# A change to a kernel

A Trainium2 kernel in raw Bass. Each change is traced through the code before it is run; then its result is given, and at the end why.

## The inputs

From the reference program:

~~~python
D_MODEL = 1024
BATCH = 1
SEQ = 512
DEPTH = 1
DEC_BATCH = 8
DEC_SEQ = 8
PAST_LEN = 4096
PAGE_SIZE = 128
N_BRANCH = 4
BR_WIDTH = D_MODEL // 2
SGU_GROUPS = 4
SGU_CHUNK = 128
SGU_GDIM = BR_WIDTH // SGU_GROUPS
LRU_HEADS = 4
LRU_HDIM = BR_WIDTH // LRU_HEADS
CONV_W = 4
LRU_C = 8.0
POOL_WINDOWS = (2, 4, 8, 16)
POOL_GROUPS = len(POOL_WINDOWS)
POOL_GDIM = BR_WIDTH // POOL_GROUPS
POOL_BUF = max(POOL_WINDOWS) - 1
HG_HEADS = 4
HG_DK = BR_WIDTH // HG_HEADS
HG_DV = BR_WIDTH // HG_HEADS
HG_CHUNK = 64
N_MEM = 256
X_HEADS = 4
X_HDIM = D_MODEL // X_HEADS
N_EXPERTS = 16
N_GROUPS = 4
EXPERTS_PER_GROUP = N_EXPERTS // N_GROUPS
TOP_K = 2
D_EXPERT = D_MODEL // 2
DN_ALPHA = (2 * DEPTH) ** 0.25
DN_BETA = (8 * DEPTH) ** -0.25
LN_EPS = 1e-5
RMS_EPS = 1e-6
SPLIT_POINTS = tuple(BR_WIDTH * k for k in range(1, 10))
IN_WIDTH = 9 * BR_WIDTH + N_BRANCH * D_MODEL
kernel_name = 'hybrid_gated_sgu_rglru_pool_hgrn2_moe_step'
~~~

The reference program's inputs, by name, type and shape:

~~~text
x_prompt: float32 [1, 512, 1024]
x_sample: float32 [8, 8, 1024]
mem_prompt: float32 [1, 256, 1024]
cache_mem_k: float32 [1, 8, 256, 4, 256]
cache_mem_v: float32 [1, 8, 256, 4, 256]
state_conv: float32 [1, 8, 3, 512]
state_rglru: float32 [1, 8, 512]
state_pool: float32 [1, 8, 15, 512]
state_hgrn: float32 [1, 8, 4, 128, 128]
ln_in_g: float32 [1024]
ln_in_b: float32 [1024]
w_in: float32 [1, 1024, 8704]
b_in: float32 [1, 8704]
sgu_ln_g: float32 [1, 512]
sgu_ln_b: float32 [1, 512]
sgu_w: float32 [1, 4, 128, 128]
sgu_b: float32 [1, 4, 128]
conv_w: float32 [1, 4, 512]
conv_b: float32 [1, 512]
lru_wr: float32 [1, 4, 128, 128]
lru_br: float32 [1, 512]
lru_wi: float32 [1, 4, 128, 128]
lru_bi: float32 [1, 512]
lru_lambda: float32 [1, 512]
pool_w: float32 [1, 4, 128, 128]
pool_b: float32 [1, 512]
pool_scale: float32 [1, 512]
hgrn_lb: float32 [1, 512]
hgrn_norm_g: float32 [1, 128]
w_branch: float32 [1, 4, 512, 1024]
w_out: float32 [1, 1024, 1024]
x_wq: float32 [1, 1024, 1024]
x_wk: float32 [1, 1024, 1024]
x_wv: float32 [1, 1024, 1024]
x_wo: float32 [1, 1024, 1024]
ln_g: float32 [1, 3, 1024]
ln_b: float32 [1, 3, 1024]
router_w: float32 [1024, 16]
router_b: float32 [16]
e_wg: float32 [1, 16, 1024, 512]
e_wu: float32 [1, 16, 1024, 512]
e_wd: float32 [1, 16, 512, 1024]
~~~

## The kernel

This version passes the check below. Parts that the changes do not touch are left out, as marked.

~~~python
from contextlib import ExitStack
import numpy as np
import concourse.bass as bass
from concourse import mybir
F32 = mybir.dt.float32
F32R = mybir.dt.float32r
I32 = mybir.dt.int32
ALU = mybir.AluOpType
ACT = mybir.ActivationFunctionType
AX = mybir.AxisListType.X
D = 1024
W = 512
TP = 512
NSEQ, LSEQ = 8, 8
TS = NSEQ * LSEQ
T = TP + TS
P = 128
KD = D // P
KW = W // P
TILES = [P] * (TP // P) + [TS]
NT = len(TILES)
HALF = T // 2
# ... lines 23 to 25 left out
NE, NG, EPG, DE = 16, 4, 4, 512
ALPHA = 2.0 ** 0.25
LN_EPS, RMS_EPS = 1e-5, 1e-6
# ... lines 29 to 31 left out
LEVELS = (64, 32, 16, 8, 4, 2, 1)
SLOT = 2048
ITEMS = TP // P + NSEQ
PEEL = 4
MOE_T = 24
SPARE = MOE_T - NE
RAW, HIS, LEAD = 10, 5, 4
GU, GV, GY, GX, GC, GQ, GF, GI, GO, GZ = range(10)
PAR_BIN = 0
# ... lines 41 to 45 left out
C_ID, C_ONE, C_TRI, C_STRI, C_MASK = 0, 128, 256, 384, 512
# ... lines 47 to 50 left out
C_N = C_RC + 4 * 16
# ... lines 52 to 76 left out
def psum_schedule():
    uses, count = {}, [0] * 8
    def add(name, bank):
        uses[name] = (bank, count[bank])
        count[bank] += 1
# ... lines 82 to 135 left out
        low(f"att{t}b")
        add(f"zT{t}a", 4 + 2 * t % 3)
        add(f"zT{t}b", 4 + (2 * t + 1) % 3)
# ... lines 139 to 144 stand in the diff
    return uses, merge_base
def query_units():
    return [(c, 2 * m + half) for half in range(2) for c in range(4) for m in range(2)]
def expert_steps():
    steps, pieces = [("x", 0)], []
# ... lines 150 to 171 left out
def mixer_steps():
# ... lines 173 to 177 left out
    for h in range(1, KW):
        at = 15 * h - 13
# ... lines 180 to 182 left out
    weight = {"prep": 5, "keys": 2, "out": 2, "norm": 3}
# ... lines 184 to 299 left out
    slots = [2, RING, RING + 1, RING + 2, 0, 1, 3, RING + 3, 4, 5, 2, 3]
# ... lines 301 to 308 left out
Z_RAW, Z_HI = 4, 3
RING = 6
STEP = 256
def trunk(nc, x_p, x_s, mem, ck, cv, st_conv, st_h, st_pool, st_hg, ln_in_g, ln_in_b, w_in, b_in, sgu_g, sgu_b_ln,
# ... lines 313 to 315 left out
    uses, merge_base = psum_schedule()
    moe_steps, pieces = expert_steps()
# ... lines 318 to 327 left out
    x2_d = nc.dram_tensor("x2_scratch", (T, D), F32, kind="Internal").ap()
    ys_d = nc.dram_tensor("expert_rows", (MOE_T * P, D), F32, kind="Internal").ap()
    with ExitStack() as ctx:
        base = 16512
        def place(name, at, shape, dtype=F32):
            size = int(np.prod(shape[1:]))
            assert base + 4 * (at + size) <= 229344, name
            return nc.alloc_sbuf_tensor_at(name, shape, dtype, offset=base + 4 * at, align_bytes=4)
        def sem(name):
            return ctx.enter_context(nc.semaphore(name))
# ... lines 338 to 360 left out
        lnb = place("lnb", 36864, [P, D])
        s_old = place("s_old", 35840, [P, NSEQ, P])
        s_new = place("s_new", 36864, [P, NSEQ, P])
        cst = place("cst", 37888, [P, C_N])
# ... lines 365 to 402 left out
        small = place("small", 53164, [P, 44])
# ... lines 404 to 426 left out
        xg = place("xg", 10240, [P, 2, D])
        xgT_hi = place("xgT_hi", 12288, [P, KD, P], F32R)
        xgT_lo = place("xgT_lo", 13312, [P, KD, P], F32R)
        y_out = place("y_out", 14336, [P, 2, D])
        hs = place("hs", 16384, [P, DE])
        hT_hi = place("hT_hi", 52160, [P, 4, P], F32R)
# ... lines 433 to 441 stand in the diff
        cols = place("cols", 42424, [P, 12, 20])
        ints = place("ints", 42664, [P, 5, 8], I32)
        eid = place("eid", 42704, [P, SPARE], I32)
        eidf = place("eidf", 42728, [P, SPARE])
# ... lines 446 to 452 stand in the diff
        places = place("places", 30704, [P, P])
        tile_starts = place("tile_starts", 30832, [P, MOE_T])
        tile_numbers = place("tile_numbers", 30856, [P, MOE_T])
        slots = place("slots", 30880, [P, 2 * NT])
        slot_tiles = place("slot_tiles", 30896, [P, 2 * NT])
        tokens = place("tokens", 30912, [P, 2 * NT])
        bank = [ctx.enter_context(nc.psum_tensor(f"bank{b}", [P, 512], F32)) for b in range(8)]
        full = [sem(f"bank{b}_full") for b in range(8)]
        free = [sem(f"bank{b}_free") for b in range(8)]
# ... lines 462 to 464 left out
        def acquire(eng, name):
            b, n = uses[name]
            if n:
                eng.wait_ge(free[b], n)
            return bank[b], full[b]
        def loop_wait(eng, semaphore, value):
            eng.wait_ge(semaphore, value)
            eng.sem_inc(passed, 1)
# ... lines 473 to 501 left out
        def arrived(eng, name):
            b, n = uses[name]
            eng.wait_ge(full[b], n + 1)
            return bank[b], free[b]
# ... lines 506 to 512 left out
        ln_var, ln_std, ln_out = sem("norm_variance"), sem("norm_deviation"), sem("norm_written")
# ... lines 514 to 548 left out
        x2_stored, rt_landed, rt_logit, rt_chosen, rt_slots, rt_eid = (
            sem("x2_stored"), sem("router_inputs_landed"), sem("router_scores"), sem("experts_chosen"),
            sem("slots_written"), sem("tile_experts"))
        hot_ready, xg_landed = sem("slot_table_one_hots"), [sem("rows0_gathered"), sem("rows1_gathered")]
        ys_stored, ya_landed = [sem("expert_rows0_stored"), sem("expert_rows1_stored")], [sem(f"later_rows{t}_gathered") for t in range(NT)]
        w_landed = [sem(f"expert_weights{k}_landed") for k in range(RAW)]
        count_ready = sem("count_constants_ready")
        w_hi_done, w_lo_done, w_first = sem("expert_weights_hi"), sem("expert_weights_lo"), sem("first_halves_used")
        x_hi_out, h_hi_out = sem("expert_rows_hi"), sem("hidden_rows_hi")
        spare_landed, spare_rows, spare_stored = sem("spare_weights_landed"), sem("spare_rows_gathered"), sem("spare_rows_stored")
        def piece_used(eng, n):
            kind, e, part = pieces[n]
            if kind == "d" or part:
                b, use = uses[{"g": f"eG{e}", "u": f"eU{e}", "d": f"eY{chr(39) * part}{e}"}[kind]]
                eng.wait_ge(full[b], use + 1)
# ... lines 564 to 574 stand in the diff
        rows_filled = sem("unused_tiles_filled")
        PAR_LOADS, RAW_LOADS, SMALL_LOADS = 9, 4 + NSEQ, 3
        block = ctx.enter_context(nc.Block())
        @block.sync
        def _(sp):
            def load_x(t):
                src = x_p[0, P * t:P * t + P, :] if t < NT - 1 else x_s.rearrange("b t d -> (b t) d")
                sp.dma_start(x_tok[0:TILES[t], t, :], src).then_inc(x_in[t], 16)
            def slot_free(n):
                if chunks[n][3]:
                    b, use = uses[chunks[n][3]]
                    sp.wait_ge(full[b], use + 1)
            def load(n, parts):
                slot_free(n)
                for dst, src in parts:
                    sp.dma_start(dst, src).then_inc(landed[chunks[n][1]], 16)
# ... lines 591 to 594 left out
            for n, name in enumerate(z_chunks):
                if 1 <= n <= 3:
                    load_x(n)
                if n >= Z_RAW:
                    b, use = uses[z_last[z_chunks[n - Z_RAW]]]
# ... lines 600 to 611 left out
            def merge_load(wait, i, d):
                if isinstance(i, int) and 8 * i + d < 2:
                    b, use = uses[f"v{NT - 1}_{d}"]
# ... lines 615 to 635 left out
            def store_rows(e):
                for name in (f"eY{e}", f"eY'{e}"):
                    b, use = uses[name]
                    sp.wait_ge(free[b], use + 1)
                sp.dma_start(ys_d[P * e:P * e + P, :], y_out[:, e % 2, :]).then_inc(ys_stored[e % 2], 16)
            for n, (kind, e, part) in enumerate(pieces):
                if n >= RAW:
                    piece_used(sp, n - RAW)
                elif n < 4:
                    b, use = uses[f"O{ITEMS - 1}"]
                    sp.wait_ge(full[b], use + 1)
                else:
                    b, use = uses[f"att{NT - 1}b"]
                    sp.wait_ge(full[b], use + 1)
                sp.dma_start(w_raw[n % RAW][:], piece_source(kind, e, part)).then_inc(w_landed[n % RAW], 16)
# ... lines 651 to 664 stand in the diff
                    with sp.If(used > i):
                        b, use = uses[f"eY'{NE + i - 1}"]
                        sp.wait_ge(full[b], use + 1)
                        e = sp.value_load(eid[0:1, i:i + 1], min_val=0, max_val=NE - 1)
                        for k in range(6):
                            if k >= 4:
                                src = e_wd[0, bass.ds(e, 1), :, 512 * (k % 2):512 * (k % 2) + 512].rearrange("a (k p) n -> p (a k) n", p=P)
                            else:
                                w = (e_wg, e_wu)[k // 2][0, bass.ds(e, 1)].rearrange("a (p k) n -> p (a k) n", p=P)
                                src = w[:, 4 * (k % 2):4 * (k % 2) + 4, :]
                            sp.dma_start(w_raw[k][:], src).then_inc(spare_landed, 16)
# ... lines 676 to 682 stand in the diff
                dst = y_p[0, P * t:P * t + P, :] if t < NT - 1 else y_s.rearrange("b t d -> (b t) d")
                sp.dma_start(dst, x_tok[0:TILES[t], t, :]).then_inc(y_stored, 16)
            sp.wait_ge(y_stored, 16 * NT)
        @block.scalar
        def _(act):
            seen = [0]
            def link(ins):
                seen[0] += 1
                ins.then_inc(act_step, 1)
                act.wait_ge(act_step, seen[0])
            def copy_out(name, dst, cols, rows=P):
                ps, fr = arrived(act, name)
                act.activation(dst, ps[0:rows, cols[0]:cols[1]] if len(dst.shape) == 2 else
                               ps[0:rows, cols[0]:cols[1]].rearrange("p (a b) -> p a b", a=dst.shape[1]),
                               ACT.Copy).then_inc(fr, 1)
            act.dma_start(lng[:], ln_in_g.unsqueeze(0).broadcast_to([P, D])).then_inc(ld_first, 16)
            act.dma_start(lnb[:], ln_in_b.unsqueeze(0).broadcast_to([P, D])).then_inc(ld_first, 16)
            act.dma_start(cst[:, C_ID:C_ID + P], cst_in[:, C_ID:C_ID + P]).then_inc(ld_cst, 16)
# ... lines 701 to 705 left out
            def z_out(step):
# ... lines 707 to 714 left out
                col = {"u": GU, "yg": GY, "xb": GX, "c": GC, "q": GQ, "f": GF, "go": GO}[g] * KW + j
                b = pc[:, col:col + 1]
                fn = {"yg": ACT.Gelu_apprx_tanh, "q": ACT.Silu, "go": ACT.Silu}.get(g, ACT.Identity)
                at = half * HALF
                if g == "xb":
                    if half == 0:
                        act.activation(xpad[:, j, 3:3 + HALF], ps[:, 0:HALF], fn, bias=b).then_inc(fr, 1)
                    else:
                        act.activation(xpad[:, j, 3 + HALF:3 + TP], ps[:, 0:PH], fn, bias=b)
                        dst = xpad[:, j, 3 + TP:].rearrange("p (b t) -> p b t", b=NSEQ)[:, :, 3:]
# ... lines 725 to 732 left out
            def released(eng, name):
                b, n = uses[name]
                eng.wait_ge(free[b], n + 1)
# ... lines 736 to 978 left out
            act.activation(count_cst[:, 1, :], cst[:, C_ONE:C_ONE + P], ACT.Copy).then_inc(count_ready, 1)
# ... lines 980 to 991 left out
            act.activation(rsc[0:TS, 0, NE * (NT - 1):], ps[0:TS, NE * (NT - 1):NE * NT], ACT.Sigmoid).then_inc(fr, 1)
            weights_hi(1)
            weights_hi(2)
            weights_hi(3)
            act.wait_ge(x2_stored, 16 * NT)
# ... lines 997 to 1002 stand in the diff
                    b, use = uses[f"eH{e - 1}"]
                    act.wait_ge(full[b], use + 1)
                act.activation(hs[:], ps[:, :], ACT.Silu).then_inc(fr, 1)
            for what, n in moe_steps:
                if what == "w":
                    kind, e, part = pieces[n]
                    if n + LEAD < len(pieces):
                        weights_hi(n + LEAD)
                    if (kind, e, part) == ("g", 0, 1):
                        gated(0)
                    if kind == "d":
# ... lines 1014 to 1019 stand in the diff
                        ps, _ = arrived(act, f"eX{chr(39) * s}{n}")
                        act.activation(xgT_hi[:, 4 * s:4 * s + 4, :], ps[:, :].rearrange("p (a b) -> p a b", a=4),
                                       ACT.Copy).then_inc(x_hi_out, 1)
                else:
                    ps, _ = arrived(act, f"eH{n}")
                    act.activation(hT_hi[:], ps[:, :].rearrange("p (a b) -> p a b", a=4), ACT.Copy).then_inc(h_hi_out, 1)
# ... lines 1026 to 1028 left out
            with act.If(used > 0):
                for i in range(SPARE):
                    with act.If(used > i):
                        copy_out(f"eX{NE + i}", spare_xT[:, 0:4, :], (0, 512))
# ... lines 1033 to 1049 stand in the diff
                link(act.activation(sums[:, 1:2], sums[:, 1:2], ACT.Copy, scale=-1.0 / D))
                link(act.activation(mean, sums[:, 0:1], ACT.Identity, bias=sums[:, 1:2], scale=-1.0 / D))
                for s in range(2):
                    link(act.activation(spare, bank[sum_banks[t][s]][0:rows, :], ACT.Square, bias=mean, accum_out=squares[:, s:s + 1]))
                link(act.activation(squares[:, 1:2], squares[:, 1:2], ACT.Identity, bias=small[0:rows, 37:38], scale=1.0 / D))
                act.activation(std, squares[:, 0:1], ACT.Sqrt, bias=squares[:, 1:2], scale=1.0 / D).then_inc(act_mean, 1)
            for t in range(NT):
# ... lines 1057 to 1065 stand in the diff
            def mm(out, lhsT, rhs, start, stop):
                return pe.matmul(out, lhsT, rhs, start=start, stop=stop)
            def three(out, x_hi, x_lo, w_hi, w_lo, start, stop):
                mm(out, x_hi, w_hi, start, False)
                mm(out, x_hi, w_lo, False, False)
                return mm(out, x_lo, w_hi, False, stop)
            def released(name):
                b, n = uses[name]
                pe.wait_ge(free[b], n + 1)
# ... lines 1075 to 1471 left out
            router(NT - 1).then_inc(full[uses["rt"][0]], 1)
            pe.wait_ge(rt_chosen, 1)
            pe.wait_ge(count_ready, 1)
# ... lines 1475 to 1479 left out
            mm(ps[:, NE * NT:NE * (NT + 1)], count_cst[0:TS, 1, :], chosen_r[0:TS, NE * (NT - 1):NE * NT], False, True).then_inc(fu, 1)
            pe.wait_ge(hot_ready, 1)
            ps, fu = acquire(pe, "tab")
            for j in range(2 * NT):
# ... lines 1484 to 1495 stand in the diff
                pe.wait_ge(free[b], use + 1)
                ps, fu = acquire(pe, f"eH{t}")
                for e in range(4):
                    m = pe.transpose(ps[:, P * e:P * e + P], hs[:, P * e:P * e + P], ident)
                m.then_inc(fu, 1)
# ... lines 1501 to 1508 stand in the diff
                    pe.wait_ge(w_lo_done, n + 1)
                    hi, lo = w_hi[n % HIS], w_lo[n % RAW]
                    if kind == "d":
# ... lines 1512 to 1525 left out
                    m.then_inc(fu if part else w_first, 1)
            used = tiles_used(pe)
            with pe.If(used > 0):
                for i in range(SPARE):
# ... lines 1530 to 1536 stand in the diff
                        for g, name in enumerate(("eG", "eU")):
                            ps, fu = acquire(pe, f"{name}{t}")
                            for k in range(KD):
                                m = mm(ps[:, :], spare_xT[:, k, :], w_raw[2 * g + k // 4][:, k % 4, :], k == 0, k == KD - 1)
# ... lines 1541 to 1543 left out
                        for s in range(2):
                            ps, fu = acquire(pe, f"eY{chr(39) * s}{t}")
                            for k in range(KW):
                                m = mm(ps[:, :], spare_hT[:, k, :], w_raw[4 + s][:, k, :], k == 0, k == KW - 1)
                            m.then_inc(fu, 1)
# ... lines 1549 to 1578 stand in the diff
            def link(ins):
                seen[0] += 1
                ins.then_inc(dve_step, 1)
                dve.wait_ge(dve_step, seen[0])
            def released(name):
                b, n = uses[name]
                dve.wait_ge(free[b], n + 1)
            n_ln = [0]
            def norm_stats(x, rows):
                o = 16 * (n_ln[0] % 2)
                size = x.shape[-1]
                pieces = size // 512
                for k in range(pieces):
                    ins = dve.bn_stats(small[0:rows, o + 6 * k:o + 6 * k + 6], x[:, 512 * k:512 * k + 512])
                    link(ins)
                link(dve.bn_aggr(small[0:rows, o + 12:o + 14], small[0:rows, o:o + 6 * pieces]))
                dve.tensor_scalar(small[0:rows, o + 14:o + 15], small[0:rows, o + 13:o + 14], LN_EPS, None,
                                  ALU.add).then_inc(ln_var, 1)
# ... lines 1597 to 1926 left out
            def tile_of(t):
                return x_tok[0:TILES[t], t, :]
# ... lines 1929 to 2080 left out
            dve.tensor_copy(table[:, 0:MOE_T], ps[:, 0:MOE_T]).then_inc(fr, 1)
# ... lines 2082 to 2088 left out
            link(dve.tensor_tensor(arr["weight"], arr["score"], arr["chosen"], ALU.mult))
# ... lines 2090 to 2096 left out
            link(dve.tensor_reduce(col["wa"][:, 0:NT], by(arr["scratch"], NE), AX, ALU.add))
            link(dve.tensor_tensor(arr["scratch"], arr["combine"], arr["scratch"], ALU.subtract))
            link(dve.tensor_reduce(col["wb"][:, 0:NT], by(arr["scratch"], NE), AX, ALU.add))
# ... lines 2100 to 2111 stand in the diff
                    if n + LEAD < len(pieces):
# ... lines 2113 to 2127 stand in the diff
                        dve.wait_ge(x_hi_out, 2 * n + s + 1)
# ... lines 2129 to 2138 stand in the diff
                    with dve.If(used > i):
                        ps, fr = arrived(dve, f"eX'{NE + i}")
# ... lines 2141 to 2188 stand in the diff
            def link(ins):
                rounded[0] += 1
                ins.then_inc(pool_step, 1)
                pool.wait_ge(pool_step, rounded[0])
            def rows_of(ap):
                return ap.unsqueeze(0).broadcast_to([P, ap.shape[0]])
            def load_rows(dst, src, s=None):
                pool.dma_start(dst, rows_of(src)).then_inc(s or ld_rows, 16)
            pool.memset(raw_sb[0:TS], 0.0).then_inc(zeroed, 1)
# ... lines 2198 to 2201 left out
            at = 0
            for src in (b_in_rows, conv_w[0].rearrange("k (c p) -> (k c) p", p=P),
                        *(v.rearrange("a (c p) -> (a c) p", p=P) for v in (conv_b, lru_br, lru_bi, lru_lam, pool_b, pool_s)),
                        norm_g):
                pool.dma_start(par[at:at + src.shape[0], :], src).then_inc(ld_par, 16)
# ... lines 2207 to 2214 left out
            def released(name):
                b, n = uses[name]
                pool.wait_ge(free[b], n + 1)
# ... lines 2218 to 2361 left out
            def load_memory(n, values):
                item = loads[n]
                kset = attention_item(item)[2]
                if (n, values) in q_before:
                    b, use = uses[q_before[n, values]]
                    pool.wait_ge(full[b], use + 1)
                if n >= 3 - values:
                    before = loads[n - 2] if n > 2 else 3
                    b, use = uses[("O3b" if before == 3 else f"O{before}") if values else f"KT{loads[n - 3]}_3"]
# ... lines 2371 to 2375 left out
                dst, landed_kv = ((kv_k, k_landed), (kv_v, v_landed))[values]
                pool.dma_start(dst[kset][:], src.rearrange("(m p) h d -> p m (h d)", p=P)).then_inc(landed_kv[kset], 16)
            for c in range(2):
# ... lines 2379 to 2382 left out
                for k in range(KD):
                    ins = pool.tensor_copy(wx_hi[c][:, k], raw[:, k])
                link(ins)
                for k in range(KD):
                    ins = pool.tensor_tensor(wx_lo[c][:, k], raw[:, k], wx_hi[c][:, k].bitcast(F32), ALU.subtract)
                ins.then_inc(wq_lo_done, 1)
# ... lines 2389 to 2402 left out
            link(pool.memset(table[:, MOE_T:], 0))
            for t in range(NT):
                pool.wait_ge(ln_out, 2 * NT + t + 1)
                pool.dma_start(x2_d[P * t:P * t + TILES[t], :], x_tok[0:TILES[t], t, :]).then_inc(x2_stored, 16)
# ... lines 2407 to 2469 stand in the diff
        "state_hgrn", "ln_in_g", "ln_in_b", "w_in", "b_in", "sgu_ln_g", "sgu_ln_b", "sgu_w", "sgu_b", "conv_w", "conv_b",
        "lru_wr", "lru_br", "lru_wi", "lru_bi", "lru_lambda", "pool_w", "pool_b", "pool_scale", "hgrn_norm_g",
# ... lines 2472 to 2493 left out
~~~

## The check

Each version is built for the chip and then run in the instruction-level simulator with its race detector on. The run must end, and the outputs must be finite and agree with the reference within bounds. A version can fail by a data race, a semaphore race, a deadlock, NaN or inf, wrong values, a read of memory that it has not written, or a refusal by the build. The simulator fills memory that was never written with NaN and refuses most reads of bytes that still belong to an earlier tile.

## Change 1, to the kernel above

~~~diff
--- before.py
+++ after.py
@@ -139,6 +139,8 @@
     add("rt", 7)
     add("pos", 4)
     add("tab", 5)
+    for name, b in (("oh0", 6), ("oh1", 7), ("oh2", 4), ("sw", 7)):
+        add(name, b)
     for t in range(MOE_T):
         for name, b in (("eG", 0), ("eU", 1), ("eX", 2), ("eX'", 3), ("eH", 4), ("eY", 5), ("eY'", 6)):
             add(f"{name}{t}", b)
@@ -433,9 +435,20 @@
         hT_lo = place("hT_lo", 30976, [P, 4, P], F32R)
         spare_xT = place("spare_xT", 12288, [P, KD, P])
         spare_hT = place("spare_hT", 52160, [P, 4, P])
-        ya = [place(f"ya{t}", at, [P, D]) for t, at in enumerate((49088, 50112, 51136, 11264, 40640))]
+        ya = [place(f"ya{t}", at, [P, D]) for t, at in enumerate((49088, 50112, 51136, 29184, 40640))]
         yb = [place(f"yb{t}", 25088 + D * t if t < NT - 1 else 48064, [P, D]) for t in range(NT)]
-        pair_diag = place("pair_diag", 29184, [P, 1 + 2 * NT, P])
+        y_hi_last = place("last_rows_hi", 14336, [P, 2, D], F32R)
+        y_lo_last = place("last_rows_lo", 10240, [P, 2, D], F32R)
+        spare_xg = place("spare_xg", 0, [P, D])
+        spare_y = place("spare_y", 1024, [P, D])
+        picks = place("last_tiles_picked", 14336, [P, 2 * NT, 2, P], F32R)
+        hot_last = place("last_tiles_one_hot", 38400, [P, 2 * T], F32R)
+        hot_col = place("hot_col", 39680, [P, 2 * NT, MOE_T], F32R)
+        w_split = place("pair_weights_split", 39920, [P, 2, 2, NT], F32R)
+        w_last = place("last_tiles_weights", 39940, [P, 2 * NT, 4], F32R)
+        slot_w = place("slot_weights", 39980, [P, 4])
+        w_rows = place("pair_weights", 39984, [P, 2, 2 * NT])
+        fin = place("final_statistics", 40520, [P, NT, 16])
         rsc = place("rsc", 40640, [P, 17, NT * NE])
         c2 = place("c2", 42000, [P, C2_N])
         rbias = place("rbias", 42408, [P, NE])
@@ -446,7 +459,6 @@
         used_tiles = place("used_tiles", 42816, [P, 1], I32)
         table = place("table", 42752, [P, MOE_T + 2], I32)
         hot_row = place("hot_row", 29184, [P, 2 * NT, P], F32R)
-        hot_col = place("hot_col", 30464, [P, 2 * NT, MOE_T], F32R)
         hot_scratch = place("hot_scratch", 30464, [P, 2 * NT, MOE_T])
         count_cst = place("count_constants", 30976, [P, 2, P], F32R)
         chosen_r = place("chosen_r", 31232, [P, NE * (NT + 1)], F32R)
@@ -564,11 +576,11 @@
             else:
                 eng.wait_ge(w_first, sum(1 for k, _, p in pieces[:n + 1] if k != "d" and p == 0))
         yb_landed = [sem(f"earlier_rows{t}_gathered") for t in range(NT)]
-        diag_ready, sum_full, sum_free = sem("pair_diagonals"), sem("expert_sums_full"), sem("expert_sums_free")
+        slot_weighted, sum_full, sum_free = sem("slot_weights"), sem("expert_sums_full"), sem("expert_sums_free")
         BY_ACT = (1, 3, 4)
         act_mean = sem("final_means")
         rows_scaled, terms_added = sem("token_rows_scaled"), sem("ready_by_vector")
-        FIRST_PASS = P * (NE - 3)
+        STORED = P * (NE - 2)
         last_written, y_stored = sem("last_norm_written"), sem("y_stored")
         sum_banks = [(0, 1), (2, 3), (4, 7), (5, 6), (0, 1)]
         ld_first = sem("first_norm_rows_landed")
@@ -651,14 +663,7 @@
                 before = n - RAW - 3
                 if before >= 0 and pieces[before][0] == "d" and pieces[before][2] == 1:
                     store_rows(pieces[before][1])
-            for e in range(NE - 3, NE - 1):
-                store_rows(e)
-            e = NE - 1
-            for s, name in enumerate((f"eY{e}", f"eY'{e}")):
-                b, use = uses[name]
-                sp.wait_ge(free[b], use + 1)
-                half = slice(512 * s, 512 * s + 512)
-                sp.dma_start(ys_d[P * e:P * e + P, half], y_out[:, e % 2, half]).then_inc(ys_stored[e % 2], 16)
+            store_rows(NE - 3)
             used = tiles_used(sp)
             with sp.If(used > 0):
                 for i in range(SPARE):
@@ -676,7 +681,7 @@
                         for name in (f"eY{NE + i}", f"eY'{NE + i}"):
                             b, use = uses[name]
                             sp.wait_ge(free[b], use + 1)
-                        sp.dma_start(ys_d[P * (NE + i):P * (NE + i) + P, :], y_out[:, 0, :]).then_inc(spare_stored, 16)
+                        sp.dma_start(ys_d[P * (NE + i):P * (NE + i) + P, :], spare_y[:]).then_inc(spare_stored, 16)
                     sp.sem_inc(passed, 1)
             for t in range(NT):
                 sp.wait_ge(last_written, t + 1)
@@ -997,6 +1002,16 @@
             for t in range(NT):
                 rows = x_tok[0:TILES[t], t, :]
                 act.activation(rows, rows, ACT.Copy, scale=ALPHA).then_inc(rows_scaled, 1)
+            act.wait_ge(hot_ready, 1)
+            for j in range(2 * NT):
+                for k in range(2):
+                    ins = act.activation(picks[:, j, k, :], cst[:, C_ID:C_ID + P], ACT.Copy,
+                                         scale=hot_scratch[:, j, NE - 2 + k:NE - 1 + k])
+            ins.then_inc(count_ready, 1)
+            for n in range(3):
+                size = 512 if n < 2 else 2 * TS
+                ps, fr = arrived(act, f"oh{n}")
+                act.activation(hot_last[:, 512 * n:512 * n + size], ps[:, 0:size], ACT.Copy).then_inc(fr, 1)
             def gated(e):
                 ps, fr = arrived(act, f"eG{e}")
                 if e:
@@ -1014,6 +1029,11 @@
                         ps, fr = arrived(act, f"eY{chr(39) * part}{e}")
                         if e >= 2 and part == 0:
                             act.wait_ge(ys_stored[e % 2], 16 * (e // 2))
+                        if e >= NE - 2:
+                            act.wait_ge(slot_weighted, 2)
+                            act.activation(y_hi_last[:, e - NE + 2, 512 * part:512 * part + 512], ps[:, :], ACT.Copy,
+                                           scale=slot_w[:, e - NE + 2:e - NE + 3]).then_inc(x_hi_out, 1)
+                            continue
                         act.activation(y_out[:, e % 2, 512 * part:512 * part + 512], ps[:, :], ACT.Copy).then_inc(fr, 1)
                 elif what == "x":
                     for s in range(2):
@@ -1033,17 +1053,14 @@
                         gated(NE + i)
                         copy_out(f"eH{NE + i}", spare_hT[:], (0, 512))
                         ps, fr = arrived(act, f"eY{NE + i}")
-                        act.wait_ge(ys_stored[0], 16 * (NE // 2))
                         if i:
                             act.wait_ge(spare_stored, 16 * i)
-                        act.activation(y_out[:, 0, 0:512], ps[:, :], ACT.Copy).then_inc(fr, 1)
+                        act.activation(spare_y[:, 0:512], ps[:, :], ACT.Copy).then_inc(fr, 1)
                     act.sem_inc(passed, 1)
             def act_statistics(t):
-                rows, o = TILES[t], 16 * (t % 2)
-                sums, mean, squares, std = (small[0:rows, o + a:o + b] for a, b in ((0, 2), (12, 13), (4, 6), (15, 16)))
+                rows = TILES[t]
+                sums, mean, squares, std = (fin[0:rows, t, a:b] for a, b in ((0, 2), (12, 13), (4, 6), (15, 16)))
                 spare = hs[0:rows, :]
-                if t > 1:
-                    act.wait_ge(last_written, t - 1)
                 for s in range(2):
                     act.wait_ge(sum_full, 2 * t + s + 1)
                     link(act.activation(spare, bank[sum_banks[t][s]][0:rows, :], ACT.Copy, accum_out=sums[:, s:s + 1]))
@@ -1057,9 +1074,9 @@
                 if t in BY_ACT:
                     act_statistics(t)
                 else:
-                    rows, o = TILES[t], 16 * (t % 2)
+                    rows = TILES[t]
                     act.wait_ge(ln_var, n_ln + 2 * NT + sum(1 for u in range(t) if u not in BY_ACT) + 1)
-                    act.activation(small[0:rows, o + 15:o + 16], small[0:rows, o + 14:o + 15], ACT.Sqrt).then_inc(ln_std, 1)
+                    act.activation(fin[0:rows, t, 15:16], fin[0:rows, t, 14:15], ACT.Sqrt).then_inc(ln_std, 1)
         @block.tensor
         def _(pe):
             ident = cst[:, C_ID:C_ID + P]
@@ -1484,12 +1501,29 @@
                 rows = TILES[j % NT]
                 m = mm(ps[:, 0:MOE_T], hot_row[0:rows, j, :], hot_col[0:rows, j, :], j == 0, j == 2 * NT - 1)
             m.then_inc(fu, 1)
-            def turn_gathered(t, u):
+            pe.wait_ge(count_ready, 2)
+            for t in range(NT):
+                rows = TILES[t]
+                if t % 2 == 0:
+                    ps, fu = acquire(pe, f"oh{t // 2}")
+                for j in (t, t + NT):
+                    m = mm(ps[:, 256 * (t % 2):256 * (t % 2) + 2 * rows].rearrange("p (k r) -> p k r", k=2), hot_row[0:rows, j, :],
+                           picks[0:rows, j, :, 0:rows], j == t, j != t)
+                if t % 2 or t == NT - 1:
+                    m.then_inc(fu, 1)
+            def last_weights():
+                pe.wait_ge(slot_weighted, 1)
+                ps, fu = acquire(pe, "sw")
+                for j in range(2 * NT):
+                    rows = TILES[j % NT]
+                    m = mm(ps[:, 0:4], hot_row[0:rows, j, :], w_last[0:rows, j, :], j == 0, j == 2 * NT - 1)
+                m.then_inc(fu, 1)
+            def turn_gathered(t, source):
                 for s in range(2):
                     ps, fu = acquire(pe, f"eX{chr(39) * s}{t}")
                     for e in range(4):
                         c = 4 * s + e
-                        m = pe.transpose(ps[:, P * e:P * e + P], xg[:, u, c:D:KD], ident)
+                        m = pe.transpose(ps[:, P * e:P * e + P], source[:, c:D:KD], ident)
                     m.then_inc(fu, 1)
             def turn_hidden(t):
                 b, use = uses[f"eU{t}"]
@@ -1501,8 +1535,10 @@
             for what, n in moe_steps:
                 if what == "x":
                     pe.wait_ge(xg_landed[n % 2], 16 * (n // 2 + 1))
-                    turn_gathered(n, n % 2)
+                    turn_gathered(n, xg[:, n % 2])
                 elif what == "h":
+                    if n == 0:
+                        last_weights()
                     turn_hidden(n)
                 else:
                     kind, e, part = pieces[n]
@@ -1530,7 +1566,7 @@
                     t = NE + i
                     with pe.If(used > i):
                         pe.wait_ge(spare_rows, 16 * (i + 1))
-                        turn_gathered(t, 0)
+                        turn_gathered(t, spare_xg)
                         released(f"eX{t}")
                         released(f"eX'{t}")
                         pe.wait_ge(spare_landed, 96 * (i + 1))
@@ -1549,30 +1585,33 @@
                         released(f"eY{t}")
                         released(f"eY'{t}")
                     pe.sem_inc(passed, 1)
+                pe.wait_ge(terms_added, 4 * NT + 2)
             def summed(t, s, weights, rows_of_pair, start, stop):
                 rows = TILES[t]
-                return mm(bank[sum_banks[t][s]][0:rows, :], weights[0:rows, 0:rows],
-                          rows_of_pair[0:rows, 512 * s:512 * s + 512], start, stop)
-            def first_terms(t):
-                if t == 3:
-                    released(f"eY{NE - 1}")
-                    released(f"eY'{NE - 1}")
+                depth = P if not start else rows
+                return mm(bank[sum_banks[t][s]][0:rows, :], weights[0:depth, 0:rows],
+                          rows_of_pair[0:depth, 512 * s:512 * s + 512], start, stop)
+            def last_terms(t):
+                rows = TILES[t]
                 if t == 4:
                     pe.wait_ge(sum_free, 1)
                 pe.wait_ge(terms_added, NT + 2 + t + 1)
                 for s in range(2):
                     summed(t, s, cst[:, C_ID:C_ID + P], x_tok[:, t, :], True, False)
-            for t in range(3):
-                first_terms(t)
-            pe.wait_ge(diag_ready, NT)
+                for s in range(2):
+                    for k in range(2):
+                        hot = hot_last[:, 256 * t + rows * k:256 * t + rows * k + rows]
+                        summed(t, s, hot, y_hi_last[:, k, :], False, False)
+                        m = summed(t, s, hot, y_lo_last[:, k, :], False, k == 1)
+                    m.then_inc(sum_full, 1)
+            released("sw")
+            for n in range(3):
+                released(f"oh{n}")
+            for e in (NE - 2, NE - 1):
+                released(f"eY{e}")
+                released(f"eY'{e}")
             for t in range(NT):
-                if t == NT - 1:
-                    first_terms(t)
-                pe.wait_ge(ya_landed[t], 32)
-                for s in range(2):
-                    summed(t, s, pair_diag[:, t, :], ya[t][:], False, True).then_inc(sum_full, 1)
-                if t == 0:
-                    first_terms(3)
+                last_terms(t)
         @block.vector
         def _(dve):
             seen = [0]
@@ -2100,12 +2139,32 @@
             link(dve.tensor_scalar(slots[:], slots[:], -1.0, None, ALU.add))
             dve.tensor_copy(ints[:, 0, 0:NT], slots[:, 0:NT])
             dve.tensor_copy(ints[:, 1, 0:NT], slots[:, NT:]).then_inc(rt_slots, 1)
+            pair_w = cols[:, 9:11, 0:NT]
+            by_pair = slots[:].rearrange("p (a t) -> p a t", a=2)
+            dve.scalar_tensor_tensor(w_rows[:, 0].rearrange("p (a t) -> p a t", a=2), by_pair, float(STORED), pair_w, ALU.is_lt, ALU.mult)
+            dve.scalar_tensor_tensor(w_rows[:, 1].rearrange("p (a t) -> p a t", a=2), by_pair, float(P * NE), pair_w, ALU.is_ge, ALU.mult)
+            link(dve.tensor_copy(w_split[:, 0], pair_w))
+            link(dve.tensor_tensor(w_split[:, 1], pair_w, w_split[:, 0].bitcast(F32), ALU.subtract))
+            picked = hot_scratch[:, :, NE - 2:NE]
+            for k in range(2):
+                w = w_split[:, k].rearrange("p a t -> p (a t)").bitcast(F32)
+                ins = dve.tensor_tensor(w_last[:, :, 2 * k:2 * k + 2], picked, w.unsqueeze(2).to_broadcast([P, 2 * NT, 2]), ALU.mult)
+            ins.then_inc(slot_weighted, 1)
             weights_lo(3)
             dve.wait_ge(x2_stored, 16 * NT)
             def times_up(t):
                 ps, fr = arrived(dve, f"eU{t}")
                 released(f"eG{t}")
                 dve.tensor_tensor(hs[:], hs[:], ps[:, :], ALU.mult).then_inc(fr, 1)
+            def add_rows(t, y, weight):
+                rows, x = TILES[t], tile_of(t)
+                return dve.scalar_tensor_tensor(x, y[0:rows, :], weight[0:rows], x, ALU.mult, ALU.add)
+            def stored_terms(t):
+                dve.wait_ge(rows_scaled, t + 1)
+                dve.wait_ge(ya_landed[t], 16)
+                link(add_rows(t, ya[t], w_rows[:, 0, t:t + 1]))
+                dve.wait_ge(yb_landed[t], 16)
+                add_rows(t, yb[t], w_rows[:, 0, NT + t:NT + t + 1]).then_inc(terms_added, 1)
             for what, n in moe_steps:
                 if what == "w":
                     kind, e, part = pieces[n]
@@ -2113,15 +2172,19 @@
                         weights_lo(n + LEAD)
                     if (kind, part) == ("u", 1):
                         times_up(e)
-                    if kind == "d" and part:
-                        if e < NT:
-                            ident = cst[:, C_ID:C_ID + P]
-                            dve.tensor_scalar(pair_diag[:, e, :], ident, col["wa"][:, e:e + 1], None, ALU.mult).then_inc(diag_ready, 1)
-                            if e == 0:
-                                link(dve.tensor_scalar(slot_tiles[:], slots[:], float(FIRST_PASS), float(P * 4 * NE), ALU.is_lt, ALU.mult))
-                                link(dve.tensor_tensor(slots[:], slots[:], slot_tiles[:], ALU.add))
-                                dve.tensor_copy(ints[:, 2, 0:NT], slots[:, 0:NT])
-                                dve.tensor_copy(ints[:, 3, 0:NT], slots[:, NT:]).then_inc(rt_slots, 1)
+                        if e == NE - 1:
+                            stored_terms(0)
+                    if kind == "d" and e >= NE - 2:
+                        k, half = e - NE + 2, slice(512 * part, 512 * part + 512)
+                        ps, fr = arrived(dve, f"eY{chr(39) * part}{e}")
+                        dve.wait_ge(x_hi_out, 2 * NE + 2 * k + part + 1)
+                        dve.scalar_tensor_tensor(y_lo_last[:, k, half], ps[:, :], slot_w[:, k:k + 1], y_hi_last[:, k, half].bitcast(F32),
+                                                 ALU.mult, ALU.subtract).then_inc(fr, 1)
+                    if (kind, e, part) == ("d", 0, 1):
+                        link(dve.tensor_scalar(slot_tiles[:], slots[:], float(P * NE), float(P * 4 * NE), ALU.is_lt, ALU.mult))
+                        link(dve.tensor_tensor(slots[:], slots[:], slot_tiles[:], ALU.add))
+                        dve.tensor_copy(ints[:, 2, 0:NT], slots[:, 0:NT])
+                        dve.tensor_copy(ints[:, 3, 0:NT], slots[:, NT:]).then_inc(rt_slots, 1)
                 elif what == "x":
                     for s in range(2):
                         ps, fr = arrived(dve, f"eX{chr(39) * s}{n}")
@@ -2129,10 +2192,21 @@
                         dve.tensor_tensor(xgT_lo[:, 4 * s:4 * s + 4, :], ps[:, :].rearrange("p (a b) -> p a b", a=4),
                                           xgT_hi[:, 4 * s:4 * s + 4, :].bitcast(F32), ALU.subtract).then_inc(fr, 1)
                 else:
+                    if n == 0:
+                        ps, fr = arrived(dve, "sw")
+                        link(dve.tensor_copy(slot_w[:, 2:4], ps[:, 2:4]))
+                        dve.tensor_tensor(slot_w[:, 0:2], ps[:, 0:2], slot_w[:, 2:4], ALU.add).then_inc(fr, 1)
+                        dve.wait_ge(fr, uses["sw"][1] + 1)
+                        dve.sem_inc(slot_weighted, 1)
                     ps, fr = arrived(dve, f"eH{n}")
                     dve.wait_ge(h_hi_out, n + 1)
                     dve.tensor_tensor(hT_lo[:], ps[:, :].rearrange("p (a b) -> p a b", a=4), hT_hi[:].bitcast(F32),
                                       ALU.subtract).then_inc(fr, 1)
+                    if n == NE - 1:
+                        stored_terms(1)
+                        stored_terms(2)
+            stored_terms(3)
+            stored_terms(4)
             used = tiles_used(dve)
             with dve.If(used > 0):
                 for i in range(SPARE):
@@ -2141,48 +2215,44 @@
                         dve.tensor_copy(spare_xT[:, 4:8, :], ps[:, :].rearrange("p (a b) -> p a b", a=4)).then_inc(fr, 1)
                         times_up(NE + i)
                         ps, fr = arrived(dve, f"eY'{NE + i}")
-                        dve.wait_ge(ys_stored[0], 16 * (NE // 2))
                         if i:
                             dve.wait_ge(spare_stored, 16 * i)
-                        dve.tensor_copy(y_out[:, 0, 512:1024], ps[:, :]).then_inc(fr, 1)
+                        dve.tensor_copy(spare_y[:, 512:1024], ps[:, :]).then_inc(fr, 1)
                     dve.sem_inc(passed, 1)
+                dve.wait_ge(terms_added, 2 * NT + 2)
                 for t in range(NT):
-                    dve.wait_ge(yb_landed[t], 48)
-            def earlier_term(t):
-                rows = TILES[t]
-                dve.wait_ge(yb_landed[t], 32)
-                x = tile_of(t)
-                dve.scalar_tensor_tensor(x, yb[t][0:rows, :], col["wb"][0:rows, t:t + 1], x, ALU.mult, ALU.add).then_inc(terms_added, 1)
-            dve.wait_ge(rows_scaled, NT)
-            for t in range(NT):
-                earlier_term(t)
+                    dve.wait_ge(ya_landed[t], 32)
+                    add_rows(t, ya[t], w_rows[:, 1, t:t + 1]).then_inc(terms_added, 1)
+                    dve.wait_ge(yb_landed[t], 32)
+                    dve.wait_ge(terms_added, 2 * NT + 3 + 2 * t)
+                    add_rows(t, yb[t], w_rows[:, 1, NT + t:NT + t + 1]).then_inc(terms_added, 1)
             dve.wait_ge(ld_rows, 144)
             first = n_ln[0]
             for t in range(NT + 1):
                 if t < NT and t not in BY_ACT:
-                    rows, o = TILES[t], 16 * (t % 2)
+                    rows = TILES[t]
+                    f = fin[0:rows, t]
                     for s in range(2):
                         dve.wait_ge(sum_full, 2 * t + s + 1)
-                        link(dve.bn_stats(small[0:rows, o + 6 * s:o + 6 * s + 6], bank[sum_banks[t][s]][0:rows, :]))
-                    link(dve.bn_aggr(small[0:rows, o + 12:o + 14], small[0:rows, o:o + 12]))
-                    dve.tensor_scalar(small[0:rows, o + 14:o + 15], small[0:rows, o + 13:o + 14], LN_EPS, None,
-                                      ALU.add).then_inc(ln_var, 1)
+                        link(dve.bn_stats(f[:, 6 * s:6 * s + 6], bank[sum_banks[t][s]][0:rows, :]))
+                    link(dve.bn_aggr(f[:, 12:14], f[:, 0:12]))
+                    dve.tensor_scalar(f[:, 14:15], f[:, 13:14], LN_EPS, None, ALU.add).then_inc(ln_var, 1)
                     n_ln[0] += 1
                 if t:
                     u, rows, x = t - 1, TILES[t - 1], tile_of(t - 1)
-                    o = 16 * (u % 2)
+                    f = fin[0:rows, u]
                     if u in BY_ACT:
                         dve.wait_ge(act_mean, sum(1 for v in BY_ACT if v <= u))
                     for s in range(2):
                         half = slice(512 * s, 512 * s + 512)
-                        ins = dve.scalar_tensor_tensor(x[:, half], bank[sum_banks[u][s]][0:rows, :], small[0:rows, o + 12:o + 13],
+                        ins = dve.scalar_tensor_tensor(x[:, half], bank[sum_banks[u][s]][0:rows, :], f[:, 12:13],
                                                        lng[0:rows, half], ALU.add if u in BY_ACT else ALU.subtract, ALU.mult)
                     ins.then_inc(sum_free, 1)
                     dve.wait_ge(sum_free, t)
                     if u not in BY_ACT:
                         dve.wait_ge(ln_std, first + sum(1 for v in range(t) if v not in BY_ACT))
-                    link(dve.reciprocal(small[0:rows, o + 14:o + 15], small[0:rows, o + 15:o + 16]))
-                    dve.scalar_tensor_tensor(x, x, small[0:rows, o + 14:o + 15], lnb[0:rows], ALU.mult, ALU.add).then_inc(last_written, 1)
+                    link(dve.reciprocal(f[:, 14:15], f[:, 15:16]))
+                    dve.scalar_tensor_tensor(x, x, f[:, 14:15], lnb[0:rows], ALU.mult, ALU.add).then_inc(last_written, 1)
         @block.gpsimd
         def _(pool):
             rounded = [0]
@@ -2407,63 +2477,48 @@
             pool.wait_ge(ln_out, 3 * NT)
             load_rows(lng[:], ln_g[0, 2])
             load_rows(lnb[:], ln_b[0, 2])
-            def gather(t, u):
-                return pool.indirect_dma_start(xg[:, u, :], None, x2_d, bass.IndirectOffsetOnAxis(ap=table[:, t:t + 1], axis=0))
+            def gather(t, dst):
+                return pool.indirect_dma_start(dst[:], None, x2_d, bass.IndirectOffsetOnAxis(ap=table[:, t:t + 1], axis=0))
             released("tab")
             pool.wait_ge(x2_stored, 16 * NT)
             for e in range(2):
-                gather(e, e).then_inc(xg_landed[e], 16)
+                gather(e, xg[:, e, :]).then_inc(xg_landed[e], 16)
             for what, n in moe_steps:
                 if what == "x" and n + 2 < NE:
                     b, use = uses[f"eX'{n}"]
                     pool.wait_ge(full[b], use + 1)
-                    gather(n + 2, n % 2).then_inc(xg_landed[n % 2], 16)
+                    gather(n + 2, xg[:, n % 2, :]).then_inc(xg_landed[n % 2], 16)
             def gather_pairs(t, y, k, end):
                 rows = TILES[t]
                 return pool.indirect_dma_start(y[0:rows, :], None, ys_d[0:end], bass.IndirectOffsetOnAxis(ap=ints[0:rows, k, t:t + 1], axis=0),
                                                bounds_check=end - 1, oob_is_err=False)
-            ALL = P * MOE_T
-            pool.wait_ge(rt_slots, 2)
-            pool.wait_ge(ys_stored[0], 16 * (NE // 2 - 1))
-            pool.wait_ge(ys_stored[1], 16 * (NE // 2 - 2))
-            gather_pairs(4, ya[4], 0, FIRST_PASS).then_inc(ya_landed[4], 16)
-            b, use = uses[f"eX'{NE - 1}"]
-            pool.wait_ge(full[b], use + 1)
-            gather_pairs(3, ya[3], 0, FIRST_PASS).then_inc(ya_landed[3], 16)
-            piece_used(pool, pieces.index(("d", NE - 3, 0)))
-            for t in range(2):
-                gather_pairs(t, yb[t], 1, FIRST_PASS).then_inc(yb_landed[t], 16)
+            pool.wait_ge(rt_slots, 1)
+            for k in range(2):
+                pool.wait_ge(ys_stored[k], 16 * (NE // 2 - 1))
             piece_used(pool, pieces.index(("d", NE - 3, 1)))
-            for t in range(2, 4):
-                gather_pairs(t, yb[t], 1, FIRST_PASS).then_inc(yb_landed[t], 16)
-            piece_used(pool, pieces.index(("g", NE - 1, 0)))
-            gather_pairs(4, yb[4], 1, FIRST_PASS).then_inc(yb_landed[4], 16)
-            gather_pairs(0, ya[0], 0, FIRST_PASS).then_inc(ya_landed[0], 16)
-            piece_used(pool, pieces.index(("g", NE - 1, 1)))
-            for t in (1, 2):
-                gather_pairs(t, ya[t], 0, FIRST_PASS).then_inc(ya_landed[t], 16)
-            pool.wait_ge(ys_stored[1], 16 * (NE // 2 - 1))
-            pool.wait_ge(ys_stored[0], 16 * (NE // 2))
+            for k in range(2):
+                piece_used(pool, pieces.index(("g", NE - 1, k)))
+            released("sw")
             for t in range(NT):
-                pool.wait_ge(yb_landed[t], 16)
-                gather_pairs(t, yb[t], 3, P * (NE - 1)).then_inc(yb_landed[t], 16)
+                gather_pairs(t, ya[t], 0, STORED).then_inc(ya_landed[t], 16)
+                gather_pairs(t, yb[t], 1, STORED).then_inc(yb_landed[t], 16)
             used = tiles_used(pool)
             with pool.If(used > 0):
+                pool.wait_ge(rt_slots, 2)
                 for i in range(SPARE):
                     with pool.If(used > i):
                         b, use = uses[f"eX'{NE + i - 1}"]
                         pool.wait_ge(full[b], use + 1)
-                        gather(NE + i, 0).then_inc(spare_rows, 16)
+                        piece_used(pool, pieces.index(("d", NE - 1, 1)))
+                        gather(NE + i, spare_xg).then_inc(spare_rows, 16)
                         pool.wait_ge(spare_stored, 16 * (i + 1))
                     pool.sem_inc(passed, 1)
-                pool.wait_ge(ys_stored[1], 16 * (NE // 2 + 1))
+                pool.wait_ge(terms_added, 2 * NT + 2)
                 for t in range(NT):
-                    pool.wait_ge(yb_landed[t], 32)
-                    gather_pairs(t, yb[t], 1, ALL).then_inc(yb_landed[t], 16)
-            pool.wait_ge(ys_stored[1], 16 * (NE // 2 + 1))
-            for t in range(NT):
-                pool.wait_ge(ya_landed[t], 16)
-                gather_pairs(t, ya[t], 2, ALL).then_inc(ya_landed[t], 16)
+                    pool.wait_ge(ya_landed[t], 16)
+                    gather_pairs(t, ya[t], 2, P * MOE_T).then_inc(ya_landed[t], 16)
+                    pool.wait_ge(yb_landed[t], 16)
+                    gather_pairs(t, yb[t], 3, P * MOE_T).then_inc(yb_landed[t], 16)
             pool.wait_ge(out_stored, 16 * 7)
             pool.wait_ge(hg_stored, 32 * KW)
 _INS = ["x_prompt", "x_sample", "mem_prompt", "cache_mem_k", "cache_mem_v", "state_conv", "state_rglru", "state_pool",
~~~

### Trace

1. Hunks in diff order.
   - Schedule: adds `oh0` (bank 6), `oh1` (7), `oh2` (4), `sw` (7).
   - Placement: moves `ya[3]` and `hot_col`; adds `last_rows_hi/lo`, `spare_xg/y`, `picks`, `hot_last`, `w_split`, `w_last`, `slot_w`, `w_rows`, `fin`. `pair_diag` goes.
   - Semaphores: `diag_ready` becomes `slot_weighted`; `STORED` = 1792.
   - Sync: experts 14 and 15 are no longer stored; spare rows leave from `spare_y`.
   - Scalar: builds `picks`, `hot_last`, `y_hi_last`; its statistics move to `fin`.
   - Tensor: `oh` and `sw` groups; last sums from one-hots.
   - Vector: weights, `stored_terms`, `y_lo_last`, spare terms.
   - GpSimd: one gather per pair list, plus one under `used > 0`.

2. Placement, in words. `hot_last` 38400 + 1152 = 39552. `hot_col` 39680 + 240 = 39920, `w_split` to 39940, `w_last` to 39980, `slot_w` to 39984, `w_rows` to 40004. `fin` 40520 + 80 = 40600, below `rsc` at 40640. `cst` column 512 is word 38400, so the identity, ones and both triangles survive. The mask constants beyond it lie where `hot_last` is written; their last readers are left out.

3. `picks` is 10·2·128 = 2560 words, 14336 to 16896, so it covers `y_out` and `hs` (16384 to 16896). Can `gated(0)` overwrite it early? Scalar first runs `arrived(act, "oh2")`, and `oh2` becomes full only after the last `picks` matmul. Scalar's later `hs` and `y_out` writes follow on the same in-order engine.

4. `count_ready` now reaches 2. Scalar increments it on the last of 20 copies; Tensor waits for 1 earlier and 2 before `oh0`. Scalar needs only `x2_stored` and `hot_ready`, both available without the `oh` groups. `tab` is issued before that wait, so no circle forms.

5. `oh` layout. For t=0, columns 0..255 of bank 6; t=1, 256..511; t=4, bank 4 columns 0..127. The second group's start clears bits over the bank, but the first group is complete and its data stays. Copies of 512, 512, 128 give `256 * t`, matching `last_terms`; for t=4, k=1 the slice is 1088..1152. Operands are both F32R, and the output has at most 256 columns. `hot_scratch` no longer shares bytes with `hot_col`, so it can keep the indicator; the Vector lines filling both are left out.

6. Slot weights. `w_last` holds hi in columns 0:2 and lo in 2:4; `sw` gathers them. Vector copies `ps[:, 2:4]`, links, then adds with one PSUM input. Is `slot_weighted` = 2 raised by a sequencer increment before the add lands? `dve.wait_ge(fr, uses["sw"][1] + 1)` stands between them. The first increment was already consumed by Tensor before `sw`, so the order is fixed. Bank 7 passes from `oh1` to `sw` through `acquire`.

7. Experts 14 and 15. For e=14, Scalar waits `ys_stored[0]` ≥ 112, seven stores (0..12), before `y_hi_last[:, 0]` replaces `y_out` slot 0. For e=15 it waits `ys_stored[1]` ≥ 112, stores 1..13. `x_hi_out` is 32 after the x steps; the new waits are 33, 34, 35, 36, one per half. Only Vector frees the bank, once per half, after Scalar's read, so neither the count nor the bank conflicts. `y_lo_last` covers `xg`, last read for x15, whose transposes Vector has seen full.

8. Gathers. `ys_d[0:1792]` is 14 tiles; both parity waits at 112 cover all 14 with full counts. `ya[3]` (29184 to 30208) covers `hot_row`; does Tensor still read it? `released("sw")` closes this, since `sw` is the last group to use `hot_row`. `ya[4]` covers `rsc`, whose weights were taken into `w_rows` and `w_last` by then. The other buffers keep the four `piece_used` waits of the removed code.

9. Rows with slot ≥ 1792 are skipped by the bounds check, and `ya` keeps older bytes there. Zero times NaN would be NaN. The bytes are used expert weights (the `piece_used` pairs point at weight slots), the one-hots, and router arrays. These are finite data as far as printed; whether every `rsc` word under `ya[4]` was written is in left-out lines.

10. Could `stored_terms(0)` inside `("u", 1)` of e=15 hang? It needs store 13, thus Scalar's copies of `eY13`, and piece `g15`. The four `piece_used` names fit an order in which d13 and g15 precede u15; the order itself is left out. Vector issues `weights_lo(n + LEAD)` before this wait, so Tensor is not starved. Sync's last load needs only a piece ten back, then `store_rows(NE - 3)`. No edge returns to Vector.

11. `terms_added`. Its base is 7, as the earlier wait `NT + 2 + t + 1` showed with one increment per tile. Stored terms bring it to 12; the spare branch brings 22 = 4·NT+2, which Tensor awaits inside its `If`. For t=0, `yb` waits 13, reached by the `ya` add. The two stored adds to one row block are joined by `link`.

12. Coverage of pairs: slot < 1792 by `w_rows[:, 0]`, 1792..2047 by the one-hots, ≥ 2048 by `w_rows[:, 1]`. `ints` rows 2 and 3 push slots < 2048 out of bounds. GpSimd waits `terms_added` ≥ 12 before refilling, so Vector's reads are over. No pair is counted twice.

13. Spares: `spare_xg` and `spare_y` lie at 0 and 1024. The gather waits for the last piece, and `spare_y` is written after `eY16`. The region's owner is left out; were it one of `w_raw[0..5]`, spare weights would collide, but nothing printed says so.

14. Final sums. `last_terms` starts after `sw`, the three `oh`, and `eY`/`eY'` of 14 and 15 are released. Contraction depth is `rows` for the start matmul and 128 for the one-hots. t=4 reuses banks 0 and 1 after `sum_free` ≥ 1. `fin` gives each tile its own 16 words, which makes the removed `last_written` wait needless.

15. Operand legality: scales are [P,1] fp32 columns and Vector inputs start at partition 0. GpSimd touches no PSUM. The Trainium skill gives ScalarE per-partition scale operands.

16. Weighing: no printed line yields a certain fault. The riskiest access is `picks` over `hs` and `y_out`, closed by `arrived(act, f"oh{n}")`; next are the stale `ya` rows under zero weight, whose full history is unseen. The forecast is a pass.

Verdict before the run: it passes the check (chance of passing: 75 in 100).

### Result

The version passed the check. It also gave the right result on a Trainium2 chip.

## Why change 1 passed

A near version deadlocked:

~~~text
DeadlockException: Deadlock detected!
simulate(): machine quiescent with 8 timeline(s) still parked — deadlock:
  Core 0: DVE waits for an instruction of its own.
  The program has branches, so an instruction said to be still to come may never run.
  Core 0: DVE is stuck at I-15101 (EventSemaphore, just before kernel.py:2237): vector_step (Sem146) is 265 and must be >= 275. DVE I-15102 (BNStats, kernel.py:2237) would add 1, but comes 1 instruction after this wait, on the same engine; 9 more instructions would add to it.
[cut]
~~~

From that version to this one:

~~~diff
--- before.py
+++ after.py
@@ -1586,5 +1586,5 @@
                         released(f"eY'{t}")
                     pe.sem_inc(passed, 1)
-                pe.wait_ge(terms_added, 2 * NT + 3)
+                pe.wait_ge(terms_added, 4 * NT + 2)
             def summed(t, s, weights, rows_of_pair, start, stop):
                 rows = TILES[t]
@@ -2223,8 +2223,8 @@
                 for t in range(NT):
                     dve.wait_ge(ya_landed[t], 32)
-                    link(add_rows(t, ya[t], w_rows[:, 1, t:t + 1]))
+                    add_rows(t, ya[t], w_rows[:, 1, t:t + 1]).then_inc(terms_added, 1)
                     dve.wait_ge(yb_landed[t], 32)
-                    link(add_rows(t, yb[t], w_rows[:, 1, NT + t:NT + t + 1]))
-                dve.sem_inc(terms_added, 1)
+                    dve.wait_ge(terms_added, 2 * NT + 3 + 2 * t)
+                    add_rows(t, yb[t], w_rows[:, 1, NT + t:NT + t + 1]).then_inc(terms_added, 1)
             dve.wait_ge(ld_rows, 144)
             first = n_ln[0]
~~~

The fragile place is Vector's `with dve.If(used > 0):` block. `link` counts in Python while the kernel is built, but `dve_step` rises only when the instruction runs. Every later `link` waits for the Python count.

The near version called `link` twice per tile inside that block. With NT = 5 that adds 10 to the count. If the block is skipped, `vector_step` stays 10 short. The message shows exactly this: 265 against 275, with `BNStats` still to come after the wait. The stuck wait is that of the first final `link(dve.bn_stats(...))`: of the 11 links after the block (three each for tiles 0 and 2, five reciprocals), 10 are still to come, the message's one `BNStats` and 9 more. The gap of 10 implies the block was skipped in that run.

This version uses `.then_inc(terms_added, 1)` inside the block. The same-engine order between the two adds of a tile is kept by `dve.wait_ge(terms_added, 2 * NT + 3 + 2 * t)`. These values are absolute and the waits are in the block too. Tensor's `pe.wait_ge(terms_added, 4 * NT + 2)` is also inside its own `If`. From 12 the taken path goes 13, 14, up to 22, which is what Tensor awaits. On the skipped path, `last_terms` asks for at most NT + 2 + 5 = 12, which the stored terms supply.

The rule, that a build-time count must not advance in a branch that may be skipped when a wait after the branch uses it and the skipped path does not make up the increments, follows from the code and the message.

The trace in hindsight. The forecast was right. Step 11 came nearest: its counts 7, 12, 13 and 22 recount correctly, but it never asked what a skipped block does to the counter behind `link`, which is the near version's fault. Step 8 is false: "keep the four `piece_used` waits" should be three, since ("d", NE - 3, 0) is gone. Step 10 repeats it with "The four `piece_used` names"; again three. Steps 2, 9, 10 and 13 leaned on left-out lines (mask constants, `rsc` contents, piece order, owner of words 0 to 2048). The pass settles 2, 9 and 10 for these inputs. Step 13 concerns the spare branch, which the near run's message implies was skipped, so its doubt stays open: not run, if this version had the same inputs.

To carry over. When instructions move into a runtime branch, check whether a helper advances a Python-side semaphore count there, and compute every later wait for both the taken and the skipped path.
